# A change to a kernel

A Trainium2 kernel in raw Bass. Each change is traced through the code before it is run; then its result is given, and at the end why.

## The inputs

From the reference program:

~~~python
D_MODEL = 1024
BATCH = 1
SEQ = 512
DEPTH = 1
GRID_W = 64
CTX_LEN = 256
MIX_WIDTH = D_MODEL
POOL_WIDTH = MIX_WIDTH // 2
N_POOL_GROUPS = 4
POOL_GROUP_DIM = POOL_WIDTH // N_POOL_GROUPS
POOL_WINDOWS = (2, 4, 8, 16)
ATTN_WIDTH = MIX_WIDTH - POOL_WIDTH
N_HEADS = 8
HEAD_DIM = ATTN_WIDTH // N_HEADS
NA_KH = 8
NA_KW = 16
NA_QB = 16
NA_KB = 32
NA_NCB = GRID_W // NA_QB
D_FF = 4 * D_MODEL
N_MOD = 6
EPS = 1e-6
N_MEM = 256
MLA_HEADS = 4
QK_NOPE = 128
QK_ROPE = 64
QK_HEAD = QK_NOPE + QK_ROPE
V_HEAD = 128
Q_LORA = 384
KV_LORA = 256
ROPE_THETA = 10000.0
Q_BLOCK = 128
HG_HEADS = 4
HG_DK = 128
HG_DV = 128
HG_CHUNK = 64
MEM_HEADS = 4
MEM_HEAD_DIM = 128
MLA_WIDTH = MLA_HEADS * V_HEAD
HG_KWIDTH = HG_HEADS * HG_DK
HG_WIDTH = HG_HEADS * HG_DV
MEM_WIDTH = MEM_HEADS * MEM_HEAD_DIM
MIX_WIDTH_2 = MLA_WIDTH + HG_WIDTH + MEM_WIDTH
D_FF_2 = -(-8 * D_MODEL // (3 * 256)) * 256
IN_WIDTH = Q_LORA + KV_LORA + QK_ROPE + 2 * HG_KWIDTH + 2 * HG_WIDTH + MEM_WIDTH
def setup_inputs(seed=0):
    out = dict(first_inputs(seed))
    for name, value in second_inputs(seed + 1).items():
        if name != "x":
            out[name + "_2"] = value
    return out
def setup_inputs(seed=0):
    import zlib
    import numpy as np
    out = dict(_drawn_inputs(seed))
    spreads = {}
    factors = {'rpb': 8.0,
     'q_a_norm_2': 3.98,
     'mla_q_norm_2': 4.108,
     'mla_k_norm_2': 4.073,
     'hg_lb_logits_2': 8.0,
     'hg_out_norm_2': 4.307,
     'mem_q_norm_2': 3.57,
     'mla_out_norm_2': 3.622,
     'mem_out_norm_2': 3.83,
     'norm_ffn_2': 2.766}
    for name, (base, spread) in spreads.items():
        noise = np.random.default_rng([zlib.crc32(name.encode()), seed]).standard_normal(out[name].shape)
        drawn = base * np.exp(spread * noise) if base else spread * noise
        out[name] = __import__('jax').numpy.asarray(drawn.astype(out[name].dtype))
    for name, factor in factors.items():
        out[name] = (out[name] * factor).astype(out[name].dtype)
    return out
~~~

## The kernel

This version passes the check below. Parts that the changes do not touch are left out, as marked.

~~~python
import itertools
from collections import namedtuple
import numpy as np
import concourse.bass as bass
from concourse import mybir
F32 = mybir.dt.float32
F32R = mybir.dt.float32r
U8 = mybir.dt.uint8
I32 = mybir.dt.int32
ALU = mybir.AluOpType
ACT = mybir.ActivationFunctionType
AX = mybir.AxisListType.X
EPS = 1e-6
NEG = -1e30
NRAW = 4
NHL = 3
CB = 8
# ... lines 18 to 20 left out
    at = 0
# ... lines 22 to 30 left out
O_ID, O_PERM, O_NA, O_CAUSAL, O_INVF, NCST = 0, 128, 256, 1024, 1152, 1153
WIDE = {"w_in": (12, 16), "w_mem_kv_2": (4, 8), "w_in_2": (14, 18), "w_ukv_2": (4, 8)}
HALF = {"w_mlp_out": 16, "w_down_2": 11, "w_out_2": 4}
def plan_weights():
    plan = []
    def tile(name, m, ks, raw=False):
        plan.extend((name, k, m, raw) for k in ks)
    def wide(name, m0, ks):
        plan.extend((name, k, m0 + j, False) for k in ks for j in range(4))
    def group(tiles, ks):
        plan.extend((name, k, m, False) for k in ks for name, m in tiles)
    late = iter([(sec, k) for sec in range(2, 6) for k in range(8)])
    def mod_rows():
        sec, k = next(late)
        plan.extend(("w_mod", k, 8 * sec + j, True) for j in range(8))
# ... lines 46 to 61 stand in the diff
        tile("w_out", m, range(8))
    group([("w_mem_kv_2", m) for m in range(4)], range(8))
    wide("w_mem_kv_2", 4, range(8))
    for half in range(2):
        if half == 0:
            group([("w_mlp_in", m) for m in range(4)], range(8))
        for m in range(4 if half == 0 else 0, 16):
            tile("w_mlp_in", 16 * half + m, range(8))
        for m in range(8):
            if half == 0:
                mod_rows()
# ... lines 73 to 89 left out
    for half in range(2):
# ... lines 91 to 103 left out
def _wide(name, m):
    lo, hi = WIDE.get(name, (0, 0))
# ... lines 106 to 108 left out
    for at, b in enumerate(PLAN):
# ... lines 110 to 115 left out
    for at, b in enumerate(PLAN):
# ... lines 117 to 124 left out
PLACE, SPLIT, COUNT, RAISED, ROWS = _tables()
SPLIT_AT = list(SPLIT)
def done(name, k, m):
    return COUNT[PLACE[name, k, m]]
# ... lines 129 to 132 left out
def reach(name, k, m, chunks=NHL):
    n, c = number(name, k, m), PLACE[name, k, m] // CB
    return sum(SPLIT_AT[i] < c + NRAW for i in range(min(n + chunks, len(SPLIT))))
# ... lines 136 to 138 left out
    def wait_ge(self, sem, value):
        if value > self.met.get(sem.name, 0):
            self.engine.wait_ge(sem, value)
            self.met[sem.name] = value
SIGNALS = (
    "raw0 raw1 raw2 raw3 vec_in xq0_in xq1_in ident_in ctx_in cst_in pool_in xn_in bias0_in bias1_in vo_in mem_in "
# ... lines 145 to 151 stand in the diff
    "scores biased top expd recip scaled turned turned_sb weighed attended "
    "mix y y_sq m_sq k_mem v_mem post xt_sum "
    "mk_sq mk_n relu relu_sq y_half y_full lb_v lb_a "
    "post2 add2_v add2_g f_raw sig gate kk q_raw q_silu qk masks angle trig vt_a vt_v "
    "r0_mm r0_cp r0_px r0_v r0_ex r0_a r0_g r1_mm r1_cp r1_px r1_v r1_ex r1_a r1_g "
    "mq mq_sq mq_n gg om_n gg_silu gg_n "
    "lat qp qp_sq qp_g kg k_sq kg_g rope_mm rope qn qn_sq q_n kn kn_sq k_n col col_sb vl_mm vl_a vl_v "
    "mix2_hi mix2 part x2_s x2 ga silu_g gm gu x_out"
).split()
Signals = namedtuple("Signals", SIGNALS)
def before(**stages):
# ... lines 163 to 170 stand in the diff
REST = before(h1=4, hc=4, hm=4, h2=4)
LO = before(b=32, h3=8, lat=5, ml=4, h4=8, fb=22)
ROOTS = ("x ctx mem mix pre_mlp mk0 mk1 mk2 mk3 post_mlp h3 mq0 mq1 mq2 mq3 hg0 hg1 hg2 hg3 lq lk q0 q1 q2 q3 "
         "k0 k1 k2 k3 om ol ffn").split()
# ... lines 175 to 179 left out
def summed(name):
    return SUMMED.index(name) + 1
# ... lines 182 to 211 left out
    for half in range(2):
# ... lines 213 to 223 left out
    for half in range(2):
# ... lines 225 to 228 left out
BANK = _banks()
def build(nc, xt, xn, ctxt, memt, pos, wall, vec, cst, invc, hmask, rpbw, poolw, out):
    s = Signals(*[nc.alloc_semaphore(f"s_{n}") for n in SIGNALS])
    raw_in = (s.raw0, s.raw1, s.raw2, s.raw3)
    bias_in = (s.bias0_in, s.bias1_in)
    mask_in = (s.mask0_in, s.mask1_in)
    K = 1024
    base = 16512
    def at(name, offset, shape, dt=F32):
        return nc.alloc_sbuf_tensor_at(name, shape, dt, offset=base + offset)
    xT = at("xT", 0, [128, 8, 512])
    hH = at("hH", 16 * K, [128, 8, 512], F32R)
    hL = at("hL", 32 * K, [128, 8, 512], F32R)
    raw = [at("raw", (48 + 4 * i) * K, [128, CB * 128]) for i in range(NRAW)]
    wH = [at("wH", (64 + 4 * i) * K, [128, CB * 128], F32R) for i in range(NHL)]
    wL = [at("wL", (76 + 4 * i) * K, [128, CB * 128], F32R) for i in range(NHL)]
    tm = [at("tmp", (88 + 2 * i) * K, [128, 512]) for i in range(4)]
    rs = [at("rs", (96 + 2 * i) * K, [128, 512]) for i in range(2)]
    acc = [at("acc", (100 + 2 * i) * K, [128, 512]) for i in range(2)]
# ... lines 248 to 250 left out
    ones = at("ones", t0 + 5312, [128, 128])
    mod = at("mod", t0 + 5824, [128, 48, 2])
    coef = at("coef", t0 + 6208, [128, 5, 8])
# ... lines 254 to 256 left out
    R = t0 + 6656
# ... lines 258 to 261 left out
    hcH = at("hcH", R, [128, 8, 256], F32R)
    hcL = at("hcL", R + 8 * K, [128, 8, 256], F32R)
# ... lines 264 to 266 left out
    kT = at("kT", R + 32 * K, [128, 4, 512])
    kcT = at("kcT", R + 40 * K, [128, 4, 256])
    vO = at("vO", R + 44 * K, [128, 3, 512])
    vC = at("vC", R + 50 * K, [128, 2, 512])
# ... lines 271 to 277 stand in the diff
    bra = [at("bra", Q + 2880 * i, [128, 720]) for i in range(2)]
    bms = [at("bms", Q + 5760 + 3 * K * i, [128, 3, 256]) for i in range(2)]
    P1 = [at("P", Q + 11904 + 2 * K * i, [128, 512]) for i in range(3)]
    PT1 = [at("PTs", Q + 18048 + 2 * K * i, [128, 512]) for i in range(2)]
# ... lines 282 to 325 left out
    bank = [nc.alloc_psum_tensor(f"bank{i}", [128, 512], F32)[:, :] for i in range(8)]
    STAT = bank[7]
# ... lines 328 to 335 left out
    ident = cs[:, O_ID:O_ID + 128]
    perm = cs[:, O_PERM:O_PERM + 128]
    cc = vcs("cc")
# ... lines 339 to 353 left out
    def tensor_program():
        pe = Queue(nc.tensor)
        matmul, transpose = nc.tensor.matmul, nc.tensor.transpose
        freed = [None] * 8
        def claim(b):
            if freed[b]:
                pe.wait_ge(*freed[b])
            return bank[b]
        def weights(name, k, m, width=1):
# ... lines 363 to 365 left out
            lo, hi = p % CB * 128, (p % CB + width) * 128
# ... lines 367 to 371 left out
        def tile(name, m, ks, outs, part=None):
            for n, k in enumerate(ks):
                if part is not None and n not in part:
                    continue
                w_h, w_l, raise_ = weights(name, k, m)
                for o, x in outs:
                    x_h, x_l, sem, value = x(k)
                    pe.wait_ge(sem, value)
                    mm = products(o, w_h, w_l, x_h, x_l, n == 0, n == len(ks) - 1)
                if raise_:
                    mm.then_inc(s.product, 1)
        def group(tiles, ks, x, outs, beside=None):
            for n, k in enumerate(ks):
                x_h, x_l, sem, value = x(k)
                pe.wait_ge(sem, value)
                for (name, m), o in zip(tiles, outs):
                    w_h, w_l, raise_ = weights(name, k, m)
                    mm = products(o, w_h, w_l, x_h, x_l, n == 0, n == len(ks) - 1)
                    if raise_:
                        mm.then_inc(s.product, 1)
                if beside is not None:
                    beside(k)
        def rows(name, m0, ks, tokens, outs, beside=None):
            for n, k in enumerate(ks):
                w_h, w_l, raise_ = weights(name, k, m0, 4)
                for x, o in zip(tokens, outs):
# ... lines 398 to 401 left out
                    mm = matmul(o, x_l, w_h, start=False, stop=n == len(ks) - 1)
                if raise_:
                    mm.then_inc(s.product, 1)
                if beside is not None:
                    beside(k)
        def statistic(name, parts, n=512):
            o = claim(7)
            for i, (sq, lo, hi) in enumerate(parts):
                mm = matmul(o[:, 0:n], ones[lo:hi, :], sq, start=i == 0, stop=i == len(parts) - 1)
            mm.then_inc(s.summed, 1)
            freed[7] = s.root, logged(name)
        def scores(a, i, parts):
            o = claim(a.sc(i))
            for lhsT, rhs, c0, c1, first, last in parts:
                mm = matmul(o[:, c0:c1], lhsT, rhs, start=first, stop=last)
            mm.then_inc(s.scores, 1)
            freed[a.sc(i)] = s.expd, a.base + i + 1
        def turn(a, i):
            o = claim(a.pt(i))
            pe.wait_ge(s.scaled, a.base + i + 1)
            for c in range(0, a.w(i), 128):
                mm = transpose(o[:, c:c + 128], a.P[i % 3][:, c:c + 128], ident)
            mm.then_inc(s.turned, 1)
            freed[a.pt(i)] = s.turned_sb, a.base + i + 1
        def weigh(a, i, o, values):
            pe.wait_ge(s.turned_sb, a.base + i + 1)
            for n, v in enumerate(values):
                mm = matmul(o, v, a.PT[i % 2][:, 128 * n:128 * n + 128], start=n == 0, stop=n == len(values) - 1)
# ... lines 430 to 448 stand in the diff
            o = claim(7)
            pe.wait_ge(s.mod_acc, 8 * (sec - 1))
            for j in range(8):
# ... lines 452 to 486 stand in the diff
            freed[b] = s.k, 2 * (m - 8) + 1
            freed[b2] = s.k, 2 * (m - 8) + 2
            g = m - 8
            o = claim(b3)
            pe.wait_ge(s.pooled, POOL_STEPS[g])
            pe.wait_ge(s.pool_in, 32)
# ... lines 493 to 499 stand in the diff
                    for i in range(n)]
        outs = [claim(i) for i in range(6)]
        rows("w_in", 12, range(8), tokens(hH, hL, X1, 4) + tokens(hcH, hcL, XC, 2), outs, first_values)
# ... lines 503 to 526 left out
        for i in range(near.n + 3):
            if i < near.n:
                near_scores(i)
            if 0 <= i - 2 < near.n:
# ... lines 531 to 537 stand in the diff
        group([("w_out", m) for m in range(4)], range(8), MX, [claim(BANK["w_out", m]) for m in range(4)])
        for m in range(4):
            freed[BANK["w_out", m]] = s.y_sq, m + 1
        for m in range(4, 8):
            tile("w_out", m, range(8), [(claim(BANK["w_out", m]), MX)])
            freed[BANK["w_out", m]] = s.y_sq, m + 1
            if m == 5:
                pe.wait_ge(s.add_v, ADD_V.m + 7)
                statistic("mem", [(acc[1][:, 0:256], 0, 128)], 256)
        def XM(k):
            return hmH[:, k, :], hmL[:, k, :], s.rest_g if k % 2 else s.rest_v, REST.hm + k // 2 + 1
        def mixer_statistic(k):
            if k == 1:
                pe.wait_ge(s.add_g, ADD_G.y + 7)
# ... lines 552 to 556 left out
        outs = [claim(BANK["mem_v", i]) for i in range(2)]
        sums = claim(7)
        def residual_sums(k):
            pe.wait_ge(s.sq, SQ.xt + k + 1)
            matmul(sums, ones[:, :], tm[2 + k % 2][:, :], start=k == 0, stop=k == 7).then_inc(s.xt_sum, 1)
        rows("w_mem_kv_2", 4, range(8), tokens(hmH, hmL, XM, 2), outs, residual_sums)
        freed[7] = s.root, logged("pre_mlp")
# ... lines 564 to 567 left out
        for half in range(2):
# ... lines 569 to 593 left out
        group(fs, range(8), X3, [claim(BANK[t]) for t in fs])
# ... lines 595 to 609 left out
        def recurrence(which):
            ee, aa, px = EE[which], AA[which], PX[which]
            for n, h in enumerate((which, which + 2)):
                mm0, cp0, g0, v0, a0 = 11 * n, 8 * n, 10 * n, 5 * n, 3 * n
                def level(j, lhs, rhs):
                    b = next(ring)
                    o = claim(b)
                    for c in range(4):
                        d = slice(128 * c, 128 * c + 128)
                        mm = matmul(o[:, d], lhs[:, d], rhs[:, d], start=True, stop=True)
# ... lines 620 to 637 left out
                for c in range(3):
                    mm = transpose(o[:, 128 * c:128 * c + 128], ek[:, 128 * c:128 * c + 128], ident)
# ... lines 640 to 647 left out
                for c in range(3):
                    d = slice(128 * c, 128 * c + 128)
                    mm = matmul(o[:, d], ek[:, d], vt[:, c, 128 * h:128 * h + 128], start=True, stop=True)
# ... lines 651 to 657 left out
                for c in range(4):
                    d = slice(128 * c, 128 * c + 128)
                    mm = matmul(o[:, d], vt[:, c, 128 * h:128 * h + 128], aa[:, d], start=True, stop=c == 0)
                    if c:
                        mm = matmul(o[:, d], px[:, 0, 128 * (c - 1):128 * c], eq[:, d], start=False, stop=True)
# ... lines 663 to 690 left out
        def value_rows(n):
            outs = [claim(BANK["vl", 2 * n + i]) for i in range(2)]
            for k in range(2):
# ... lines 694 to 696 left out
                for i, o in enumerate(outs):
                    t = slice(256 * n + 128 * i, 256 * n + 128 * i + 128)
                    mm = products(o, x_h[:, t], x_l[:, t], w_h, w_l, k == 0, k == 1)
# ... lines 700 to 710 left out
        def dense(d):
# ... lines 712 to 729 left out
            elif d < 30:
                j = d - 28
                if j == 0:
                    o = claim(7)
                    pe.wait_ge(s.root, rooted("lk"))
                    for i in range(4):
                        mm = matmul(o[:, i:i + 1], rs[0][0:1, 128 * i:128 * i + 128], ones[0:1, 0:1], start=True,
# ... lines 737 to 824 left out
        for half in range(2):
# ... lines 826 to 845 left out
    def scalar_program():
# ... lines 847 to 849 left out
        held = [None] * 4
        def ahead(name, k, m, chunks=NHL):
            nonlocal split_n
            while split_n < reach(name, k, m, chunks):
                i = split_n
                c = SPLIT_AT[i]
                n = sum(b is not None for b in PLAN[c * CB:c * CB + CB]) * 128
                act.wait_ge(raw_in[c % NRAW], 16 * (c // NRAW + 1))
                if i >= NHL:
                    act.wait_ge(s.product, chunk_done(i - NHL))
                activation(wH[i % NHL][:, 0:n], raw[c % NRAW][:, 0:n], ACT.Copy).then_inc(s.w_hi, 1)
                split_n += 1
        def room(t):
            if held[t]:
                act.wait_ge(*held[t])
        def copy(dst, src, sem, scale=None):
            if scale is None:
                activation(dst, src, ACT.Copy).then_inc(sem, 1)
            else:
                activation(dst, src, ACT.Copy, scale=scale).then_inc(sem, 1)
        def root(name, features, dst, n=512, from_=None):
            if from_ is None:
                act.wait_ge(s.summed, summed(name))
            else:
                act.wait_ge(*from_)
            activation(dst[:, 0:n], STAT[:, 0:n], ACT.Ln, bias=eps[:, 0:1], scale=1.0 / features).then_inc(s.root, 1)
            act.wait_ge(s.root, logged(name))
            activation(dst[:, 0:n], dst[:, 0:n], ACT.Exp, scale=-0.5).then_inc(s.root, 1)
        def square(dst, src, sem):
            activation(dst, src, ACT.Square).then_inc(sem, 1)
        def exponent(a, i):
# ... lines 881 to 883 left out
            activation(a.P[i % 3][:, 0:w], bank[a.sc(i)][:, 0:w], ACT.Exp, bias=small[i % 6][:, 0:1], scale=a.scale,
# ... lines 885 to 888 left out
            act.wait_ge(s.weighed, max(a.base, g - 1))
            copy(a.PT[i % 2][:, 0:w], bank[a.pt(i)][:, 0:w], s.turned_sb)
        nc.scalar.dma_start(vecs[:, :], vec).then_inc(s.vec_in, 16)
# ... lines 892 to 926 stand in the diff
                room(t)
# ... lines 928 to 947 stand in the diff
                g = m - 8
                act.wait_ge(s.pool_mm, g + 1)
                copy(up[:, g, 0:512], bank[BANK["pool", g]], s.pool_y, vc("pool_scale", g))
        for k in range(8):
            ahead("w_in", k, 12)
        act.wait_ge(s.product, done("w_in", 7, 15))
# ... lines 954 to 956 left out
        def near_out(i):
# ... lines 958 to 962 left out
            activation(tm[0][:, :].rearrange("p (r c) -> p c r", c=64),
                       bank[near.o(i)].rearrange("p (c r) -> p c r", r=8), ACT.Copy).then_inc(s.attended, 1)
            act.wait_ge(s.attended, n + 1)
            copy(hH[:, 4 + n, :], tm[0][:, :], s.hi)
        act.wait_ge(s.rest_g, REST.hc + 4)
# ... lines 968 to 980 left out
        def mixer_tile(m):
            ahead("w_out", 7, m)
            act.wait_ge(s.product, done("w_out", 7, m))
# ... lines 984 to 1033 left out
        for j in range(8):
            act.wait_ge(s.mult, MULT.h2 + j + 1)
            activation(hH[:, j, :], tm[j % 2][:, :], ACT.Identity, bias=mod[:, 24 + j, 0:1],
                       scale=coef[:, 3, j:j + 1]).then_inc(s.hi, 1)
# ... lines 1038 to 1053 left out
        for half in range(2):
# ... lines 1055 to 1354 left out
        for half in range(2):
# ... lines 1356 to 1369 left out
    def vector_program():
        dve = Queue(nc.vector)
        tt, ts, stt = nc.vector.tensor_tensor, nc.vector.tensor_scalar, nc.vector.scalar_tensor_tensor
        late_n = 0
        def rest(low, src, high, sem):
            tt(low, src, high.bitcast(F32), ALU.subtract).then_inc(sem, 1)
        def late_rows(n):
            nonlocal late_n
            for _ in range(n):
                k, c = late_n % 8, ROWS[16 + late_n]
                dve.wait_ge(raw_in[c % NRAW], 16 * (c // NRAW + 1))
                dve.wait_ge(s.silu_c, 1)
                ck = cc[:, 2 * k:2 * k + 1]
                if k == 0:
                    dve.wait_ge(s.mod_sum, late_n // 8)
                    ts(macc[:, :], raw[c % NRAW][:, :], ck, None, ALU.mult).then_inc(s.mod_acc, 1)
                else:
                    dve.wait_ge(s.mod_acc, late_n)
                    stt(out=macc[:, :], in0=raw[c % NRAW][:, :], scalar=ck, in1=macc[:, :], op0=ALU.mult,
                        op1=ALU.add).then_inc(s.mod_acc, 1)
                late_n += 1
        def late_vector(sec):
            dve.wait_ge(s.mod_sum, sec - 1)
            tt(mod[:, 8 * sec:8 * sec + 8, 0], STAT[:, 0:8], vcs("b_mod")[:, 8 * sec:8 * sec + 8],
               ALU.add).then_inc(s.mod_late, 1)
        def top(a, i):
            g, w = a.base + i, a.w(i)
            b, sm = bank[a.sc(i)], small[i % 6]
            nc.vector.tensor_reduce(sm[:, 0:1], b[:, 0:w], AX, ALU.max, negate=True).then_inc(
                s.biased if a.scale != 1.0 else s.top, 1)
        def normalize(a, i):
            g, w, sm = a.base + i, a.w(i), small[i % 6]
            dve.wait_ge(s.expd, g + 1)
            nc.vector.reciprocal(sm[:, 2:3], sm[:, 1:2]).then_inc(s.recip, 1)
            dve.wait_ge(s.recip, g + 1)
# ... lines 1405 to 1422 stand in the diff
                stt(out=coef[:, c, f0:f0 + 4], in0=mod[:, 8 + f0:12 + f0, c], scalar=1.0,
                    in1=vcs("g_pre_mix")[:, f0:f0 + 4], op0=ALU.add, op1=ALU.mult).then_inc(s.coef_a, 1)
        def first_norm(half):
            dve.wait_ge(s.coef_a, 2 * half + 2)
            for j in range(4 * half, 4 * half + 4):
                dve.wait_ge(s.x_scaled, j + 1)
                if j >= 2:
                    dve.wait_ge(s.rest_g if j % 2 else s.rest_v, REST.h1 + j // 2)
                t = tm[j % 2][:, :]
                ts(t, xq[:, j, :], coef[:, 0, j:j + 1], mod[:, j, 0:1], ALU.mult, ALU.add).then_inc(s.full, 1)
                if j % 2 == 0:
                    dve.wait_ge(s.hi, HI.h1 + j + 1)
                    dve.wait_ge(s.full, FULL.h1 + j + 1)
                    rest(hL[:, j, :], t, hH[:, j, :], s.rest_v)
        first_vectors(0)
        first_coefficients(0)
# ... lines 1439 to 1445 stand in the diff
        for j in range(1, 8):
            dve.wait_ge(s.sq, SQ.c + j + 1)
            if j > 1:
                dve.wait_ge(s.add_v, ADD_V.c + j - 1)
            tt(acc[1][:, 0:256], acc[1][:, 0:256], tm[2 + j % 2][:, 0:256], ALU.add).then_inc(s.add_v, 1)
        def window(g):
            w = (2, 4, 8, 16)[g]
            n = POOL_STEPS[g - 1] if g else 0
            src, length, step, i = up[:, g, :], 528, 1, 0
            dve.wait_ge(s.u, g + 1)
            dve.wait_ge(s.pad, 2)
            while step < w:
                o = pa[i % 2][:, 0:length - step]
                dve.wait_ge(s.pooled, n)
                tt(o, src[:, 0:length - step], src[:, step:length], ALU.add).then_inc(s.pooled, 1)
                src, length, step, i, n = pa[i % 2], length - step, 2 * step, i + 1, n + 1
            lo = w // 2
            dve.wait_ge(s.pooled, n)
            dve.wait_ge(s.pool_in, 32)
            tt(icn[:, g, :], src[:, 8 - lo:520 - lo], icn[:, g, :], ALU.mult).then_inc(s.pooled, 1)
            dve.wait_ge(s.pooled, n + 1)
            tt(icn[:, g, :], icn[:, g, :], up[:, g, 8:520], ALU.subtract).then_inc(s.pooled, 1)
        def context_norm(j0):
            def scale(j):
                dve.wait_ge(s.root, rooted("ctx"))
                if j >= 2:
                    dve.wait_ge(s.rest_g if j % 2 else s.rest_v, REST.hc + j // 2)
                tt(tm[j % 2][:, 0:256], xc[:, j, :], rs[1][:, 0:256], ALU.mult).then_inc(s.mult, 1)
            def shift(j):
                t = tm[j % 2][:, 0:256]
                dve.wait_ge(s.hi, HI.hc + j + 1)
                dve.wait_ge(s.mult, MULT.hc + j + 1)
                ts(t, t, coef[:, 1, j:j + 1], mod[:, j, 1:2], ALU.mult, ALU.add).then_inc(s.full, 1)
                if j % 2 == 0:
                    dve.wait_ge(s.full, FULL.hc + j + 1)
                    rest(hcL[:, j, :], t, hcH[:, j, :], s.rest_v)
            scale(j0)
            scale(j0 + 1)
# ... lines 1484 to 1500 stand in the diff
        nc.vector.tensor_copy(vC[:, 0, :], bank[4]).then_inc(s.v_v, 1)
        for i in range(near.n + 3):
            if i < near.n:
                h, nb = divmod(i, 4)
                o = bank[near.sc(i)][:, 0:256]
                dve.wait_ge(s.scores, i + 1)
                dve.wait_ge(s.bias, 3 * h + 3)
                tt(o, o, bms[h % 2][:, (0, 1, 1, 2)[nb], :], ALU.add).then_inc(s.biased, 1)
                dve.wait_ge(s.biased, i + 1)
# ... lines 1510 to 1518 stand in the diff
        stt(out=coef[:, 3, :], in0=mod[:, 32:40, 0], scalar=1.0, in1=vcs("g_pre_mlp"), op0=ALU.add,
            op1=ALU.mult).then_inc(s.coef_b, 1)
        for j in range(1, 8):
            dve.wait_ge(s.m_sq, j + 1)
            if j > 1:
                dve.wait_ge(s.add_v, ADD_V.m + j - 1)
            tt(acc[1][:, 0:256], acc[1][:, 0:256], tm[2 + j % 2][:, 0:256], ALU.add).then_inc(s.add_v, 1)
        dve.wait_ge(s.root, rooted("mem"))
        dve.wait_ge(s.mix, 8)
        for j in range(9):
            if j < 8:
                if j >= 2:
                    dve.wait_ge(s.rest_g if j % 2 else s.rest_v, REST.hm + j // 2)
                stt(out=tm[j % 2][:, 0:256], in0=xm[:, j, :], scalar=vc("norm_mem_2", j), in1=rs[0][:, 0:256],
                    op0=ALU.mult, op1=ALU.mult).then_inc(s.full, 1)
            if j and j % 2:
                dve.wait_ge(s.hi, HI.hm + j)
                dve.wait_ge(s.full, FULL.hm + j)
                rest(hmL[:, j - 1, :], tm[0][:, 0:256], hmH[:, j - 1, :], s.rest_v)
        dve.wait_ge(s.root, rooted("mix"))
        dve.wait_ge(s.coef_b, 2)
        dve.wait_ge(s.xn_in, 16)
        for j in range(8):
# ... lines 1542 to 1545 left out
            tt(xT[:, j, :], xT[:, j, :], y[:, j, :], ALU.add).then_inc(s.post, 1)
        dve.wait_ge(s.root, rooted("pre_mlp"))
        dve.wait_ge(s.rest_g, REST.hm + 4)
        for j in range(9):
            if j < 8:
                if j >= 2:
                    dve.wait_ge(s.rest_g if j % 2 else s.rest_v, REST.h2 + j // 2)
# ... lines 1553 to 1590 left out
        for half in range(2):
# ... lines 1592 to 1870 left out
        for m in range(8):
# ... lines 1872 to 1878 left out
            dve.wait_ge(s.x2, m + 1)
# ... lines 1880 to 1882 left out
        for half in range(2):
            for m in range(11 * half, 11 * half + 11):
                t = tm[m % 4][:, :]
                dve.wait_ge(s.product, done("w_gate_2", 7, m))
                if m >= 4:
                    dve.wait_ge(s.hi, HI.fb + m - 3)
                elif m >= 2:
                    dve.wait_ge(s.add_g, ADD_G.x2 + 10)
                tt(t, bank[BANK["w_gate_2", m]], rsx[:, :], ALU.mult).then_inc(s.ga, 1)
                dve.wait_ge(s.gm, m + 1)
                dve.wait_ge(s.product, done("w_up_2", 7, m))
                tt(t, t, bank[BANK["w_up_2", m]], ALU.mult).then_inc(s.gu, 1)
                dve.wait_ge(s.hi, HI.fb + m + 1)
                dve.wait_ge(s.gu, m + 1)
                rest(bl[m % 11], t, bh[m % 11], s.lo)
            for m in range(8):
                dve.wait_ge(s.product, done("w_down_2", 11 * half + 10, m))
                tt(xT[:, m, :], xT[:, m, :], bank[BANK["w_down_2", 8 * half + m]], ALU.add).then_inc(s.x_out, 1)
    def gpsimd_program():
        pool = Queue(nc.gpsimd)
        tt = nc.gpsimd.tensor_tensor
        split_n = 0
        def ahead(name, k, m, chunks=NHL):
            nonlocal split_n
            while split_n < reach(name, k, m, chunks):
                i = split_n
                c = SPLIT_AT[i]
                n = sum(b is not None for b in PLAN[c * CB:c * CB + CB]) * 128
                pool.wait_ge(s.w_hi, i + 1)
                tt(wL[i % NHL][:, 0:n], raw[c % NRAW][:, 0:n], wH[i % NHL][:, 0:n].bitcast(F32),
                   ALU.subtract).then_inc(s.w_lo, 1)
                split_n += 1
        def rest(low, src, high, sem):
            tt(low, src, high.bitcast(F32), ALU.subtract).then_inc(sem, 1)
# ... lines 1917 to 1947 stand in the diff
            pool.wait_ge(s.cst_in, 16)
            if h >= 2:
                pool.wait_ge(s.biased, 4 * (h - 1))
            for n, j0 in enumerate((16, 8, 0)):
                src = bra[h % 2][:, :].rearrange("p (j f) -> p j f", f=15)[:, 16 - j0:48 - j0, 0:8][:, ::-1, ::-1]
                tt(bms[h % 2][:, n, :].rearrange("p (j f) -> p j f", f=8), src,
                   cs[:, O_NA + 256 * n:O_NA + 256 * n + 256].rearrange("p (j f) -> p j f", f=8),
                   ALU.add).then_inc(s.bias, 1)
        pool.wait_ge(s.pool_mm, 4)
        bias(0)
        for k in range(8):
            ahead("w_in", k, 12)
        for i in range(near.n + 3):
            if i % 8 == 2 and i > 2:
                n = i // 8 - 1
                pool.wait_ge(s.hi, HI.mix + MIXED[4 + n])
# ... lines 1964 to 1968 left out
            if i % 4 == 1 and i < 16:
                g = i // 4
                pool.wait_ge(s.hi, HI.mix + MIXED[g])
# ... lines 1972 to 1975 left out
        for m in range(1, 8):
            ahead("w_out", 7, m)
            if m == 5:
                for j in (1, 3, 5, 7):
                    pool.wait_ge(s.hi, HI.hm + j + 1)
                    rest(hmL[:, j, :], tm[1][:, 0:256], hmH[:, j, :], s.rest_g)
            if m > 1:
                pool.wait_ge(s.add_g, ADD_G.y + m - 1)
# ... lines 1984 to 1992 left out
        for half in range(2):
# ... lines 1994 to 2113 left out
        for m in range(8):
            ahead("w_out_2", 3, m)
            if m:
                if m > 1:
                    pool.wait_ge(s.add_g, ADD_G.x2 + 3 + m - 1)
# ... lines 2119 to 2122 left out
        for half in range(2):
# ... lines 2124 to 2134 left out
    def sync_program():
        sp = Queue(nc.sync)
        mod_n = 0
        def bias_load(h):
            if h >= 2:
# ... lines 2140 to 2153 stand in the diff
                    for h in range(2):
                        nc.sync.dma_start(vO[64 * h:64 * h + 64, i, :],
# ... lines 2156 to 2167 stand in the diff
                    nc.sync.dma_start(tm[i][:, :], hmask[:, 4 * i:4 * i + 4, :].rearrange("p l t -> p (l t)")
                                      ).then_inc(mask_in[i], 16)
            if c >= NRAW:
                f = c - NRAW
                if f in SPLIT:
                    sp.wait_ge(s.w_lo, SPLIT[f] + 1)
                elif ROWS.index(f) < 16:
                    sp.wait_ge(s.mod_mm, ROWS.index(f) + 1)
                else:
                    sp.wait_ge(s.mod_acc, ROWS.index(f) - 15)
            nc.sync.dma_start(raw[c % NRAW][:, :], wall[c]).then_inc(raw_in[c % NRAW], 16)
# ... lines 2179 to 2220 left out
def _arrays(i):
# ... lines 2222 to 2234 left out
    for n, blk in enumerate(PLAN):
        if blk is not None:
            name, k, m, _ = blk
# ... lines 2238 to 2274 left out
~~~

## The check

Each version is built for the chip and then run in the instruction-level simulator with its race detector on. The run must end, and the outputs must be finite and agree with the reference within bounds. A version can fail by a data race, a semaphore race, a deadlock, NaN or inf, wrong values, a read of memory that it has not written, or a refusal by the build. The simulator fills memory that was never written with NaN and refuses most reads of bytes that still belong to an earlier tile.

## Change 1, to the kernel above

~~~diff
--- before.py
+++ after.py
@@ -46,16 +46,14 @@
     for half in range(2):
         for k in range(8):
             plan.extend(("w_mod", k, 8 * sec + 4 * half + j, True) for sec in range(2) for j in range(4))
-    group([("w_in", m) for m in range(4)], range(8))
-    for m in range(4, 12):
-        for _ in range(1 if m < 8 else 2):
+        group([("w_in", m) for m in range(6)], range(4 * half, 4 * half + 4))
+    for m in range(6, 12):
+        tile("w_in", m, range(8))
+        for _ in range((0, 0, 2, 4, 4, 6)[m - 6]):
             mod_rows()
-        tile("w_in", m, range(8))
     for k in range(0, 8, 2):
         wide("w_in", 12, range(k, k + 2))
         mod_rows()
-        mod_rows()
-    for _ in range(4):
         mod_rows()
     group([("w_out", m) for m in range(4)], range(8))
     for m in range(4, 8):
@@ -145,7 +143,7 @@
     "pos_in mask0_in mask1_in out_done "
     "w_hi w_lo product "
     "summed root "
-    "ones silu_c mod_mm mod_row mod_col mod_ab coef_a mod_acc mod_sum mod_late coef_b coef_c "
+    "ones sel silu_c mod_mm mod_row mod_col mod_ab coef_a mod_acc mod_sum mod_late coef_b coef_c "
     "sq add_v add_g hi mult full rest_v rest_g lo "
     "x_scaled "
     "u pad q k v_a v_v pooled pool_mm pool_y bias "
@@ -163,8 +161,8 @@
     n = [0, *itertools.accumulate(stages.values())]
     return namedtuple("Before", stages)(*n[:-1])
 SQ = before(x=8, c=8, xt=8, f=8, h3=8, lat=5, om=4, x2=12)
-ADD_V = before(c=7, m=7, h3=7)
-ADD_G = before(x=7, y=7, f=7, lat=3, om=3, x2=10)
+ADD_V = before(x=3, c=7, m=7, h3=7)
+ADD_G = before(x=3, y=7, f=7, lat=3, om=3, x2=10)
 HI = before(h1=8, hc=8, mix=8, hm=8, h2=8, b=32, h3=8, lat=5, ml=4, h4=8, fb=22)
 MULT = before(hc=8, h2=8)
 FULL = before(h1=8, hc=8, hm=8, h2=8)
@@ -271,7 +269,9 @@
     up = at("up", R + 54 * K, [128, 4, 528])
     Q = R + 54 * K + 8448
     xq = at("xq", Q, [128, 8, 512])
-    mrow = [at("mrow", Q + (16 + 4 * i) * K, [2, 1024]) for i in range(2)]
+    mrow = [at("mrow", Q + (16 + 2 * i) * K, [128, 512]) for i in range(2)]
+    cond = at("cond", Q + 20 * K, [128, 8, 32])
+    sel = at("sel", Q + 21 * K, [128, 4])
     pa = [at("pa", Q + 2112 * i, [128, 528]) for i in range(2)]
     icn = at("icn", Q + 4224, [128, 4, 512])
     pw = at("pw", Q + 4224 + 8 * K, [128, 4, 128])
@@ -430,19 +430,21 @@
             mm.then_inc(s.weighed, 1)
         def first_rows(n):
             half, k = divmod(n, 8)
-            pe.wait_ge(raw_in[n % NRAW], 16 * (n // NRAW + 1))
-            pe.wait_ge(s.silu_c, 1)
+            c = ROWS[n]
+            pe.wait_ge(raw_in[c % NRAW], 16 * (c // NRAW + 1))
+            pe.wait_ge(s.silu_c, 2)
+            pe.wait_ge(s.mod_row, half)
             for i in range(2):
-                mm = matmul(bank[2 * half + i][0:2, :], cc[:, 2 * k:2 * k + 2], raw[n % NRAW][:, 512 * i:512 * i + 512],
-                            start=k == 0, stop=k == 7)
+                g = 32 * (2 * i + k % 2)
+                mm = matmul(bank[6][g:g + 32, :], cond[:, k, :], raw[c % NRAW][:, 512 * i:512 * i + 512], start=k < 2,
+                            stop=k >= 6)
             mm.then_inc(s.mod_mm, 1)
         def first_columns(half):
             o = claim(7)
-            pe.wait_ge(s.ident_in, 16)
-            pe.wait_ge(s.mod_row, 2 * half + 2)
-            for j in range(8):
-                mm = matmul(o[:, 2 * j:2 * j + 2], mrow[half][:, 128 * j:128 * j + 128], ident[0:2, 0:2],
-                            start=True, stop=True)
+            pe.wait_ge(s.sel, 3)
+            pe.wait_ge(s.mod_row, half + 1)
+            for j in range(4):
+                mm = matmul(o[:, 4 * j:4 * j + 4], mrow[half][:, 128 * j:128 * j + 128], sel[:, :], start=True, stop=True)
             mm.then_inc(s.mod_col, 1)
             freed[7] = s.mod_ab, 2 * half + 2
         def late_columns(sec):
@@ -452,35 +454,39 @@
                 mm = matmul(o[:, j:j + 1], macc[:, 128 * j:128 * j + 128], ones[:, 0:1], start=True, stop=True)
             mm.then_inc(s.mod_sum, 1)
             freed[7] = s.mod_late, sec - 1
-        pe.wait_ge(s.ones, 2)
-        for n in range(10):
+        pe.wait_ge(s.ones, 3)
+        for n in range(6):
             first_rows(n)
-        freed[0:2] = [(s.mod_row, 1), (s.mod_row, 2)]
+        pe.wait_ge(s.add_g, ADD_G.x + 3)
+        pe.wait_ge(s.add_v, ADD_V.x + 3)
+        statistic("x", [(acc[0][:, :], 0, 128), (acc[1][:, :], 0, 128)])
+        first_rows(6)
+        first_rows(7)
         first_columns(0)
-        pe.wait_ge(s.add_g, ADD_G.x + 7)
-        statistic("x", [(acc[0][:, :], 0, 128)])
-        for n in range(10, 16):
-            first_rows(n)
-        freed[2:4] = [(s.mod_row, 3), (s.mod_row, 4)]
+        freed[6] = s.mod_row, 2
         def X1(k):
             return hH[:, k, :], hL[:, k, :], s.rest_g if k % 2 else s.rest_v, REST.h1 + k // 2 + 1
         def XC(k):
             return hcH[:, k, :], hcL[:, k, :], s.rest_g if k % 2 else s.rest_v, REST.hc + k // 2 + 1
-        def second_columns(k):
-            if k == 1:
+        def second_half(k):
+            if k < 2:
+                for n in range(8 + 4 * k, 12 + 4 * k):
+                    first_rows(n)
+            if k == 2:
                 first_columns(1)
-        us = [("w_in", m) for m in range(4)]
-        outs = [claim(BANK[t]) for t in us]
-        group(us, range(8), X1, outs, second_columns)
+            if k == 7:
+                pe.wait_ge(s.add_v, ADD_V.c + 7)
+                statistic("ctx", [(acc[1][:, 0:256], 0, 128)], 256)
+        first = [("w_in", m) for m in range(6)]
+        group(first, range(8), X1, [claim(BANK[t]) for t in first], second_half)
         for m in range(4):
             freed[BANK["w_in", m]] = s.u, m + 1
-        pe.wait_ge(s.add_v, ADD_V.c + 7)
-        statistic("ctx", [(acc[1][:, 0:256], 0, 128)], 256)
         for m in range(4, 8):
-            tile("w_in", m, range(8), [(claim(BANK["w_in", m]), X1)])
+            if m >= 6:
+                tile("w_in", m, range(8), [(claim(BANK["w_in", m]), X1)])
             freed[BANK["w_in", m]] = s.q, m - 3
         for m in range(8, 12):
-            if m == 9:
+            if m == 11:
                 late_columns(2)
             b, b2, b3 = BANK["w_in", m], BANK["ctx", m], BANK["pool", m - 8]
             tile("w_in", m, range(8), [(claim(b), X1), (claim(b2)[:, 0:256], XC)])
@@ -493,7 +499,7 @@
             matmul(o, pw[:, g, :], icn[:, g, :], start=True, stop=True).then_inc(s.pool_mm, 1)
             freed[b3] = s.pool_y, g + 1
         def first_values(k):
-            if k == 3:
+            if k == 1:
                 late_columns(3)
         def tokens(h_h, h_l, x, n):
             return [lambda k, i=i: (h_h[:, k, 128 * i:128 * i + 128], h_l[:, k, 128 * i:128 * i + 128], *x(k)[2:])
@@ -531,7 +537,7 @@
                 turn(near, i - 2)
             if 0 <= i - 3 < near.n:
                 near_values(i - 3)
-            if i == 28:
+            if i == 4:
                 late_columns(4)
         def MX(k):
             return hH[:, k, :], hL[:, k, :], s.mix, MIXED[k]
@@ -892,35 +898,46 @@
         nc.scalar.dma_start(xq[:, 0:4, :], xt[:, 0:4, :]).then_inc(s.xq0_in, 16)
         nc.scalar.dma_start(xq[:, 4:8, :], xt[:, 4:8, :]).then_inc(s.xq1_in, 16)
         nc.scalar.dma_start(cs[:, 0:O_NA], cst[:, 0:O_NA]).then_inc(s.ident_in, 16)
-        act.wait_ge(s.ones, 2)
+        act.wait_ge(s.ones, 3)
         act.wait_ge(s.vec_in, 16)
+        activation(cond[:, :, 0:2], cc.rearrange("p (k c) -> p k c", c=2), ACT.Silu).then_inc(s.silu_c, 1)
         activation(cc, cc, ACT.Silu).then_inc(s.silu_c, 1)
         nc.scalar.preload_act_table_set("natural_log_exp_and_others")
         for j in range(8):
             act.wait_ge(s.xq1_in if j >= 4 else s.xq0_in, 16)
-            if j == 0:
-                square(acc[0][:, :], xq[:, 0, :], s.sq)
+            if j < 2:
+                square(acc[j][:, :], xq[:, j, :], s.sq)
             else:
                 t = 2 + j % 2
                 room(t)
                 square(tm[t][:, :], xq[:, j, :], s.sq)
-                held[t] = s.add_g, ADD_G.x + j
+                held[t] = (s.add_v, ADD_V.x + j // 2) if j % 2 else (s.add_g, ADD_G.x + j // 2)
         root("x", 1024, rs[0])
-        def first_norm(half):
-            act.wait_ge(s.coef_a, 2 * half + 2)
-            for j in range(4 * half, 4 * half + 4):
-                act.wait_ge(s.x_scaled, j + 1)
-                activation(hH[:, j, :], xq[:, j, :], ACT.Identity, bias=mod[:, j, 0:1],
-                           scale=coef[:, 0, j:j + 1]).then_inc(s.hi, 1)
+        def first_norm(j):
+            act.wait_ge(s.coef_a, 2 * (j // 4) + 2)
+            act.wait_ge(s.x_scaled, j + 1)
+            activation(hH[:, j, :], xq[:, j, :], ACT.Identity, bias=mod[:, j, 0:1],
+                       scale=coef[:, 0, j:j + 1]).then_inc(s.hi, 1)
+        ahead("w_in", 0, 0, 1)
         first_norm(0)
-        ahead("w_in", 0, 0)
+        first_norm(1)
+        ahead("w_in", 0, 0, 2)
+        first_norm(2)
+        first_norm(3)
         nc.scalar.dma_start(xc, ctxt).then_inc(s.ctx_in, 16)
         nc.scalar.dma_start(cs[:, O_NA:], cst[:, O_NA:]).then_inc(s.cst_in, 16)
-        first_norm(1)
-        ahead("w_in", 7, 3)
+        ahead("w_in", 0, 0, 3)
+        ahead("w_in", 4, 0, 1)
+        first_norm(4)
+        first_norm(5)
+        ahead("w_in", 4, 0, 2)
+        first_norm(6)
+        first_norm(7)
+        ahead("w_in", 4, 0, 3)
         for j in range(8):
             act.wait_ge(s.ctx_in, 16)
             if j == 0:
+                act.wait_ge(s.summed, summed("x"))
                 square(acc[1][:, 0:256], xc[:, 0, :], s.sq)
             else:
                 t = 2 + j % 2
@@ -928,20 +945,21 @@
                 square(tm[t][:, 0:256], xc[:, j, :], s.sq)
                 held[t] = s.add_v, ADD_V.c + j
         root("ctx", 1024, rs[1], 256)
+        for j in range(8):
+            act.wait_ge(s.mult, MULT.hc + j + 1)
+            activation(hcH[:, j, :], tm[j % 2][:, 0:256], ACT.Identity, bias=mod[:, j, 1:2],
+                       scale=coef[:, 1, j:j + 1]).then_inc(s.hi, 1)
+        ahead("w_in", 7, 6, 2)
         act.wait_ge(s.pad, 2)
-        for m in range(4):
+        for m in range(12):
+            if m >= 6:
+                ahead("w_in", 7, m)
             act.wait_ge(s.product, done("w_in", 7, m))
-            activation(up[:, m, 8:520].rearrange("p (r c) -> p c r", c=64),
-                       bank[BANK["w_in", m]].rearrange("p (c r) -> p c r", r=8), ACT.Copy).then_inc(s.u, 1)
-        for m in range(4, 12):
-            ahead("w_in", 7, m)
-            act.wait_ge(s.product, done("w_in", 7, m))
-            if m < 8:
+            if m < 4:
+                activation(up[:, m, 8:520].rearrange("p (r c) -> p c r", c=64),
+                           bank[BANK["w_in", m]].rearrange("p (c r) -> p c r", r=8), ACT.Copy).then_inc(s.u, 1)
+            elif m < 8:
                 copy(qT[:, m - 4, :], bank[BANK["w_in", m]], s.q, 0.125)
-                for j in (2 * m - 8, 2 * m - 7):
-                    act.wait_ge(s.mult, MULT.hc + j + 1)
-                    activation(hcH[:, j, :], tm[j % 2][:, 0:256], ACT.Identity, bias=mod[:, j, 1:2],
-                               scale=coef[:, 1, j:j + 1]).then_inc(s.hi, 1)
             else:
                 copy(kT[:, m - 8, :], bank[BANK["w_in", m]], s.k)
                 copy(kcT[:, m - 8, :], bank[BANK["ctx", m]][:, 0:256], s.k)
@@ -1405,18 +1423,28 @@
             ts(a.P[i % 3][:, 0:w], a.P[i % 3][:, 0:w], sm[:, 2:3], None, ALU.mult).then_inc(s.scaled, 1)
         nc.vector.memset(ones[:, :], 1.0).then_inc(s.ones, 1)
         nc.vector.memset(eps[:, :], EPS).then_inc(s.ones, 1)
+        nc.vector.memset(cond[:, :, :], 0.0).then_inc(s.ones, 1)
+        for j in (3, 5, 7):
+            dve.wait_ge(s.sq, SQ.x + j + 1)
+            dve.wait_ge(s.add_v, ADD_V.x + j // 2 - 1)
+            tt(acc[1][:, :], acc[1][:, :], tm[3][:, :], ALU.add).then_inc(s.add_v, 1)
+        dve.wait_ge(s.ident_in, 16)
+        nc.vector.memset(sel[:, :], 0.0).then_inc(s.sel, 1)
+        dve.wait_ge(s.sel, 1)
+        for i in range(2):
+            g = slice(64 * i, 64 * i + 64)
+            tt(sel[g, 2 * i:2 * i + 2], ident[g, 64 * i:64 * i + 2], ident[g, 64 * i + 32:64 * i + 34],
+               ALU.add).then_inc(s.sel, 1)
         dve.wait_ge(s.vec_in, 16)
         def first_vectors(half):
             dve.wait_ge(s.mod_mm, 8 * half + 8)
-            for i in range(2):
-                nc.vector.tensor_copy(mrow[half][:, 512 * i:512 * i + 512],
-                                      bank[2 * half + i][0:2, :]).then_inc(s.mod_row, 1)
+            nc.vector.tensor_copy(mrow[half][:, :], bank[6]).then_inc(s.mod_row, 1)
         def first_coefficients(half):
             f0 = 4 * half
             dve.wait_ge(s.mod_col, half + 1)
             for sec in range(2):
                 tt(mod[:, 8 * sec + f0:8 * sec + f0 + 4, :],
-                   STAT[:, 8 * sec:8 * sec + 8].rearrange("p (j c) -> p j c", c=2),
+                   STAT[:, 0:16].rearrange("p (j s c) -> p j s c", s=2, c=2)[:, :, sec, :],
                    view(vcs("b_mod"), 8 * sec + f0, [[1, 4], [0, 2]]), ALU.add).then_inc(s.mod_ab, 1)
             dve.wait_ge(s.mod_ab, 2 * half + 2)
             for c in range(2):
@@ -1439,7 +1467,8 @@
         dve.wait_ge(s.root, rooted("x"))
         for j in range(8):
             tt(xq[:, j, :], xq[:, j, :], rs[0][:, :], ALU.mult).then_inc(s.x_scaled, 1)
-        first_norm(0)
+            if j == 3:
+                first_norm(0)
         first_vectors(1)
         first_coefficients(1)
         first_norm(1)
@@ -1484,17 +1513,19 @@
             shift(j0)
             shift(j0 + 1)
         dve.wait_ge(s.rest_g, REST.h1 + 4)
-        for m in range(4, 12):
-            late_rows(1 if m < 8 else 2)
-            if m < 8:
-                window(m - 4)
-                context_norm(2 * m - 8)
-            if m == 9:
-                late_vector(2)
-        for k in range(1, 8, 2):
-            late_rows(2)
-            if k == 3:
-                late_vector(3)
+        for j in range(0, 8, 2):
+            context_norm(j)
+        window(0)
+        window(1)
+        late_rows(2)
+        window(2)
+        late_rows(4)
+        window(3)
+        late_rows(2)
+        late_vector(2)
+        late_rows(8)
+        late_vector(3)
+        late_rows(8)
         dve.wait_ge(s.product, done("w_in", 7, 15))
         nc.vector.tensor_copy(vE[:, 0, :], bank[0]).then_inc(s.v_v, 1)
         nc.vector.tensor_copy(vE[:, 2, :], bank[2]).then_inc(s.v_v, 1)
@@ -1510,9 +1541,7 @@
                 top(near, i)
             if 0 <= i - 1 < near.n:
                 normalize(near, i - 1)
-            if i % 8 == 3 and i < 32:
-                late_rows(1)
-            if i == 28:
+            if i == 5:
                 late_vector(4)
         dve.wait_ge(s.mod_late, 3)
         tt(coef[:, 2, :], mod[:, 16:24, 0], vcs("g_post_mix"), ALU.mult).then_inc(s.coef_b, 1)
@@ -1917,31 +1946,36 @@
         def add_squares(sums, j, there, first):
             pool.wait_ge(there, first + j + 1)
             tt(sums, sums, tm[2 + j % 2][:, :], ALU.add).then_inc(s.add_g, 1)
-        for j in range(1, 8):
-            if j > 1:
-                pool.wait_ge(s.add_g, ADD_G.x + j - 1)
+        for j in (2, 4, 6):
+            if j > 2:
+                pool.wait_ge(s.add_g, ADD_G.x + j // 2 - 1)
             add_squares(acc[0][:, :], j, s.sq, SQ.x)
-        def first_norm(half):
-            for j in range(4 * half + 1, 4 * half + 4, 2):
-                pool.wait_ge(s.full, FULL.h1 + j + 1)
-                pool.wait_ge(s.hi, HI.h1 + j + 1)
-                rest(hL[:, j, :], tm[1][:, :], hH[:, j, :], s.rest_g)
-        first_norm(0)
-        ahead("w_in", 0, 0)
+        def first_norm(j):
+            pool.wait_ge(s.full, FULL.h1 + j + 1)
+            pool.wait_ge(s.hi, HI.h1 + j + 1)
+            rest(hL[:, j, :], tm[1][:, :], hH[:, j, :], s.rest_g)
+        ahead("w_in", 0, 0, 1)
         first_norm(1)
+        ahead("w_in", 0, 0, 2)
+        first_norm(3)
+        ahead("w_in", 0, 0, 3)
+        ahead("w_in", 4, 0, 1)
+        first_norm(5)
+        ahead("w_in", 4, 0, 2)
+        first_norm(7)
+        ahead("w_in", 4, 0, 3)
         pool.wait_ge(s.hi, HI.h1 + 8)
         pool.wait_ge(s.full, FULL.h1 + 8)
         nc.gpsimd.dma_start(pw[:, :, :], poolw).then_inc(s.pool_in, 16)
         nc.gpsimd.dma_start(icn[:, :, :], invc.partition_broadcast(128)).then_inc(s.pool_in, 16)
         nc.gpsimd.memset(up[:, :, 0:8], 0.0).then_inc(s.pad, 1)
         nc.gpsimd.memset(up[:, :, 520:528], 0.0).then_inc(s.pad, 1)
-        ahead("w_in", 7, 3)
-        for m in range(4, 12):
+        for j in (1, 3, 5, 7):
+            pool.wait_ge(s.full, FULL.hc + j + 1)
+            rest(hcL[:, j, :], tm[1][:, 0:256], hcH[:, j, :], s.rest_g)
+        ahead("w_in", 7, 6, 2)
+        for m in range(6, 12):
             ahead("w_in", 7, m)
-            if m < 8:
-                j = 2 * m - 7
-                pool.wait_ge(s.full, FULL.hc + j + 1)
-                rest(hcL[:, j, :], tm[1][:, 0:256], hcH[:, j, :], s.rest_g)
         nc.gpsimd.dma_start(xT[:, :, :], xn).then_inc(s.xn_in, 16)
         def bias(h):
             pool.wait_ge(bias_in[h % 2], 16 * (h // 2 + 1))
@@ -2140,14 +2174,14 @@
                 sp.wait_ge(s.bias, 3 * (h - 1))
             nc.sync.dma_start(bra[h % 2][:, :], rpbw[h]).then_inc(bias_in[h % 2], 16)
         first_v = PLACE["w_in", 0, 12] // CB
-        late_mod = ROWS[16 + 20:16 + 24]
+        first_out = PLACE["w_out", 0, 0] // CB
         h_f = PLACE["w_in_2", 0, 10] // CB
         for c in range(NCHUNK):
             if c == first_v + NRAW:
                 sp.wait_ge(s.pool_mm, 4)
                 bias_load(0)
                 bias_load(1)
-            if c == late_mod[0] + NRAW:
+            if c == first_out:
                 sp.wait_ge(s.v_a, 2)
                 sp.wait_ge(s.v_v, 2)
                 for i in range(3):
@@ -2156,12 +2190,9 @@
                                           vE[64 - 64 * h:128 - 64 * h, i + h, :]).then_inc(s.vo_in, 16)
                 bias_load(2)
                 bias_load(3)
-            if c == late_mod[1] + NRAW:
-                bias_load(4)
-                bias_load(5)
-            if c == late_mod[2] + NRAW:
-                bias_load(6)
-                bias_load(7)
+            if c == first_out + NRAW:
+                for h in range(4, 8):
+                    bias_load(h)
             if c == h_f + NRAW:
                 sp.wait_ge(s.lo, LO.b + 32)
                 for i in range(2):
~~~

### Trace

1. Hunks, in order.
- Plan: `w_in` tiles 0 to 5 follow each half of the `w_mod` rows, k 0-3 then 4-7. Tiles 6 to 11 are followed by 0,0,2,4,4,6 late rows, and each pair of wide k's by two.
- Signals: `sel` added. `ADD_V` and `ADD_G` split x into 3+3.
- SBUF: `mrow` is [128,512] twice, plus `cond` and `sel`.
- PE: first rows go to bank 6 in four quadrants; columns use `sel`; a six-tile group; late columns moved.
- ACT: `cond`, two square sums, finer `ahead`, context norm before the `up` copies.
- DVE: odd square sum, `sel`, new late-row order.
- Pool: even square sum, reordered splits.
- SP: bias loads keyed on `first_out`.

2. Chunks (8 tiles each): rows 0-7; group 8-10; rows 11-18; group 19-21; tiles 6, 7, 8 at 22, 23, 24; rows 25-26; tile 9 at 27; rows 28-31; tile 10 at 32; rows 33-36; tile 11 at 37; rows 38-43; wide 44, rows 45-46, wide 47, rows 48-49, wide 50, rows 51-52, wide 53, rows 54-55; `w_out` at 56. Late rows before `w_out`: 16+8=24. DVE takes 2+4+2+8+8=24. The counts agree, and 8 remain for the later loop.

3. Bytes: `mrow` spans Q+16K to Q+20K, `cond` is 8·32·4=1024 bytes to Q+21K, `sel` adds 16 bytes. The old `mrow` reached Q+24K, so no growth. `P1` and `PT1` reuse this range in the attention phase, where ACT writes P after scores and PT after `turned`, both later on the PE than `first_columns(1)`. Ordered.

4. Do the four accumulations in bank 6 clobber each other? `g = 32 * (2 * i + k % 2)`: k=0 writes partitions 0 and 64, k=1 writes 32 and 96, both with start; k=2..7 accumulate. The Trainium skill's PSUM page says the trn2 zero region is the bank times the quadrants written, and that groups in different quadrants are independent. Each quadrant gets exactly one start per half. For half 1, k=0 comes after DVE's copy, since `first_columns(0)` has already waited `mod_row` 1.

5. Is all of bank 6 written before `tensor_copy(mrow[half][:, :], bank[6])`? The stationary operand is 32 columns of `cond`, so 32 rows each, 128 in all. `cond` was memset (`ones` 3) and columns 0:2 filled by ACT after `act.wait_ge(s.ones, 3)`. No unwritten byte.

6. Does `sel` gather correctly? For i, partitions 64i+c and 64i+32+c get 1 in column 2i+c, from the two `ident` slices; everything else is zero, and the adds wait `sel` 1. So output column 4j+2i+c sums both k parities for section i, feature block j. The reader uses `"p (j s c) -> p j s c"` and `[:, :, sec, :]`, the same order. Both DVE inputs start in the same quadrant. PE waits `sel` 3 = memset plus two adds.

7. `silu_c` now rises twice, and `cc` is finished only at 2, yet `late_rows` still waits 1. Can DVE read unfinished `cc`? DVE first waits `mod_mm` 8 in `first_vectors(0)`, and PE's rows waited `silu_c` 2. Ordered through the PE. The first Silu, which reads `cc`, is issued before the second, which overwrites it, so the reader is the earlier instruction.

8. Square sums. ACT writes j=0, 1 to `acc[0]`, `acc[1]`; DVE adds j=3, 5, 7 from `tm[3]` with `add_v` waits 0, 1, 2; Pool adds 2, 4, 6. Reuse of `tm[3]` at j=5 waits `add_v` 1, which is j=3's add; `tm[2]` at j=4 waits `add_g` 1, which is j=2's. Context squares overwrite `acc[1]` only after `summed("x")`, and context j=1 takes `tm[3]` after `add_v` 3. Sound.

9. Start-up deadlock? PE's statistic waits on adds DVE and Pool issue before anything needing PE. Row chunks 4-7 load after `mod_mm` 1-4. DVE then gets `mod_mm` 8 and `mod_col` 1.

10. Group with rows inside. k=0 needs chunk 8 split and `rest_v` 1. `second_half(0)` needs row chunks 11-14, thus splits 8, 9, 10 on Pool; those need ACT norms 0-3 and Pool norms 1, 3, which depend only on half 0. `second_half(1)` needs chunks 15-18, freed by rows 11-14. k=2 then calls `first_columns(1)`, and DVE copies at `mod_mm` 16. k=4 needs chunk 19: its raw slot frees after row 15, and ACT waits the product of chunk 8, finished at k=1. Chunks 20 and 21 need products of 9 and 10, finished by k=3. DVE's odd norms wait Pool norms 1, 3, 5, which Pool issues between splits in that order. No cycle.

11. Context: at k=7 PE waits `add_v` ADD_V.c+7; ACT reaches those squares after split 21. Root, DVE scales, ACT `hi`, DVE shift, Pool rest: Pool waits only `full`, but DVE waited `hi` before raising it. `tm[1]` is free since DVE waited `rest_g` REST.h1+4.

12. Late phase. Chunk 32 (tile 10) needs row 28, the third late row, after `window(2)`, which needs only `u`. Chunk 37 needs row 33, after `window(3)`. `late_columns(2)` at m=11 waits `mod_acc` 8 (rows to 34, loaded once 30 is freed), before tile 11; DVE's `late_vector(2)` then gets `mod_sum` 1. Rows 8-15 reach chunk 43, needing splits to 37 only. `late_columns(3)` after k=1 needs chunk 44, freed by row 40, and `mod_acc` 16. The last eight reach 55, needing wide splits to 50 only, which need products only to tile 11. ACT's `pool_mm` waits at m=8..11 match the windows. Bank 7 passes through `freed[7]` = `mod_late` each time.

13. `late_columns(4)` at i=4 waits `mod_acc` 24, complete before DVE's loop; DVE at i=5 takes `mod_sum` 3 after `scores` 6, which PE issues later still. No cycle.

14. SP: chunk 56 waits `v_a` and `v_v`, available after chunk 53's products. `vO` loads go first, then biases 2 and 3 behind bias counts 3 and 6. Biases 4-7 precede chunk 60, which serves `w_out` tile 4, after attention. Pool's bias calls are partly left out.

15. Are the group's six banks distinct, and clear of 6 and 7? `_banks` is left out and unchanged. Were bank 6 among them, `claim` would wait `mod_row` 2 before the rows that raise it. The printed lines do not settle this; `freed[6]` set just ahead, and the `freed` bookkeeping for m=4 and 5, fit a map with 0-5 first.

16. Weighing: no fault found on printed lines. The riskiest new access is the shared bank 6, closed by distinct quadrants and PE's `mod_row` 1 wait in `first_columns(0)`. What remains is a hang or wrong sums from the unseen bank map. The forecast is a pass.

Verdict before the run: it passes the check (chance of passing: 83 in 100).

### Result

The version deadlocked.

~~~text
DeadlockException: Deadlock detected!
simulate(): machine quiescent with 57 timeline(s) still parked — deadlock:
  core 0 I-11440: parked on SemWait { wait: SyncWait { sync_type: semaphore, id: 120, ant_name: Some("s_w_hi"), wait_mode: sem_ge_imm, wait_value: Some(17), wait_reg: None }, receive_overhead_ns: 35 }
  core 0 I-1405: parked on SemWait { wait: SyncWait { sync_type: semaphore, id: 152, ant_name: Some("s_v_a"), wait_mode: sem_ge_imm, wait_value: Some(3), wait_reg: None }, receive_overhead_ns: 29 }
[cut]
~~~

## Trying a fix

`s_w_hi` 17 is Pool's `pool.wait_ge(s.w_hi, i + 1)` for split 16, chunk 56, the first `w_out` chunk. The wide chunks are 44, 47, 50 and 53. With only rows 54-55 behind them, `reach` for `ahead("w_in", 7, 12)` admits every split below 53+4, so 56 too. ACT therefore waits for raw chunk 56 before its `v_a` copies. SP, at `if c == first_out:`, waits for `v_a` 2, and bias 6, before loading 56: a cycle. Removing the four rows before `w_out` set it off; step 14 missed it. The `s_v_a` 3 line is likely a PE wait downstream; the rest is cut. A repair must load 56 before those waits and keep 57 behind them. Shifting the block by one chunk does so without altering the plan.

~~~diff
--- before.py
+++ after.py
@@ -2182,5 +2182,5 @@
                 bias_load(0)
                 bias_load(1)
-            if c == first_out:
+            if c == first_out + 1:
                 sp.wait_ge(s.v_a, 2)
                 sp.wait_ge(s.v_v, 2)
~~~

Chunk 56 needs only row 52 consumed, which DVE does before its value copies. ACT and Pool then leave `ahead`, since 57 is not below 57; ACT raises `v_a`, Pool reaches its next bias, and SP proceeds to 57. Chunks 58 and 59 replace finished rows, and biases 4-7 still precede 60. The risk is in left-out lines: the bank map, Pool's bias calls, or a race in the attention phase that the deadlock hid. Chance of passing: 83 in 100.

The patched version passed the check.

The run confirms that the deadlock is gone and nothing it hid shows; the patched version was not run on a chip. The patch cures the cycle and keeps the new plan, giving up only `vO` and bias loads ahead of chunk 56. The cause's "must" is too strict. Loading 56 before the waits is one repair; keeping chunk 56 out of the lookahead, by a smaller `chunks` in the last `ahead` calls of ACT and Pool or by rows kept before `w_out`, would also open the cycle. No printed wait requires 57 to stay behind them. The cause's `reach` count leans on the left-out `number`, its place for the `v_a` copies on left-out ACT lines, and the forecast's next bias on left-out Pool lines.

## Why change 1 failed

The rule is the code's own bound in `reach`: within three splits of lookahead, a split-ahead loop also demands every split chunk below `c + NRAW`. A load inside that bound may not wait for work that the same engine issues after the loop.

Before the change, six row chunks followed the last wide chunk L. The wait, at `late_mod[0] + NRAW`, was also at the first `w_out` chunk, but that was L+7, outside the bound L+4.

The waits are the program's own, so a chip would hang too (not run).

The trace in hindsight. Step 14 went wrong: "chunk 56 waits `v_a` and `v_v`, available after chunk 53's products". It took for granted that ACT reaches the V copies once chunk 53 is split. No step expanded `reach`, although step 2 had already given the two chunk numbers that its bound compares. `number` is not printed, but `min(n + chunks, len(SPLIT))` and the use of `SPLIT_AT[i]` show the intent.

Step 12 counted the chunks that PE and DVE consume, and so missed that ACT and Pool demand chunks ahead of PE. Step 16 then looked for a remaining hang only in the unseen bank map. The PSUM quadrant argument of step 4 and the row counts of step 2 stand.

To carry over. When a plan change shortens the gap between two weight groups, recompute how far each engine's split-ahead loop reaches, and check that no load inside that reach waits on work which the same engine issues after the loop.
